# A change to a kernel

A Trainium2 kernel in Tile. Each change is traced through the code before it is run; then its result is given, and at the end why.

## The inputs

From the reference program:

~~~python
D_MODEL = 1024
BATCH = 1
SEQ = 1024
DEPTH = 1
HEAD_DIM = 64
D_MIX = D_MODEL
N_HEADS_A = (D_MIX // 2) // HEAD_DIM
N_KV_A = 2
N_HEADS_B = (D_MIX // 2) // HEAD_DIM
DILATED_CONFIGS = ((128, 1), (512, 4), (2048, 16))
Q_BLOCK = 128
GRID_W = 64
ROPE_THETA = 10000.0
D_FF = 2816
EPS = 1e-6
NEG_INF = -1e30
A_Q = N_HEADS_A * HEAD_DIM
A_KV = N_KV_A * HEAD_DIM
B_QKV = N_HEADS_B * HEAD_DIM
QKV_COLS = A_Q + 2 * A_KV + 3 * B_QKV
QKV_SPLITS = (A_Q, A_Q + A_KV, A_Q + 2 * A_KV, A_Q + 2 * A_KV + B_QKV, A_Q + 2 * A_KV + 2 * B_QKV)
kernel_name = "hybrid_gqa_axial_dilated_macaron_block"
_drawn_inputs = setup_inputs
def setup_inputs(seed: int = 0) -> dict:
    key = jax.random.key(seed)
    ks = jax.random.split(key, 18)
    f32 = jnp.float32
    def w(k, shape, fan_in):
        return jax.random.normal(k, shape, f32) * (fan_in ** -0.5)
    def gain(k, dim):
        return 1.0 + 0.02 * jax.random.normal(k, (DEPTH, dim), f32)
    return {
        "x": jax.random.normal(ks[0], (BATCH, SEQ, D_MODEL), f32),
        "ffn1_pre_g": gain(ks[1], D_MODEL),
        "ffn1_post_g": gain(ks[2], D_MODEL),
        "ffn1_w_gate": w(ks[3], (DEPTH, D_MODEL, D_FF), D_MODEL),
        "ffn1_w_up": w(ks[4], (DEPTH, D_MODEL, D_FF), D_MODEL),
        "ffn1_w_down": w(ks[5], (DEPTH, D_FF, D_MODEL), D_FF),
        "mix_pre_g": gain(ks[6], D_MODEL),
        "mix_post_g": gain(ks[7], D_MODEL),
        "w_qkv": w(ks[8], (DEPTH, D_MODEL, QKV_COLS), D_MODEL),
        "q_norm_g": gain(ks[9], HEAD_DIM),
        "k_norm_g": gain(ks[10], HEAD_DIM),
        "w_out": w(ks[11], (DEPTH, D_MIX, D_MODEL), D_MIX),
        "ffn2_pre_g": gain(ks[12], D_MODEL),
        "ffn2_post_g": gain(ks[13], D_MODEL),
        "ffn2_w_gate": w(ks[14], (DEPTH, D_MODEL, D_FF), D_MODEL),
        "ffn2_w_up": w(ks[15], (DEPTH, D_MODEL, D_FF), D_MODEL),
        "ffn2_w_down": w(ks[16], (DEPTH, D_FF, D_MODEL), D_FF),
    }
def setup_inputs(seed=0):
    import zlib
    import numpy as np
    out = dict(_drawn_inputs(seed))
    spreads = {}
    factors = {'ffn1_pre_g': 2.892,
     'ffn1_post_g': 4.391,
     'mix_post_g': 11.377,
     'q_norm_g': 8.0,
     'k_norm_g': 8.0,
     'ffn2_pre_g': 20.014,
     'ffn2_post_g': 34.048}
    for name, (base, spread) in spreads.items():
        noise = np.random.default_rng([zlib.crc32(name.encode()), seed]).standard_normal(out[name].shape)
        drawn = base * np.exp(spread * noise) if base else spread * noise
        out[name] = __import__('jax').numpy.asarray(drawn.astype(out[name].dtype))
    for name, factor in factors.items():
        out[name] = (out[name] * factor).astype(out[name].dtype)
    return out
~~~

## The kernel

This version passes the check below. Lines that stand in the diff are not repeated here, as marked.

~~~python
import os
from contextlib import ExitStack
import numpy as np
import concourse.bass as bass
import concourse.tile as tile
from concourse import mybir
from concourse.masks import make_identity
from concourse._compat import with_exitstack
F32 = mybir.dt.float32
FR = mybir.dt.float32r
I32 = mybir.dt.int32
AF = mybir.ActivationFunctionType
OP = mybir.AluOpType
AX = mybir.AxisListType
PSUM = bass.MemoryType.PSUM
DRAM = bass.MemoryType.DRAM
S = 1024
D = 1024
DFF = 2816
# ... lines 20 to 31 stand in the diff
    ov = out[0].rearrange("(h u c) d -> c h u d", h=2, c=4)
    def xrow(v, T):
        return v[T // 2, T % 2]
    def f32(ap):
        return ap.bitcast(F32)
    def open_pool(name, **kw):
        kw.setdefault("bufs", 1)
        return tc.alloc_tile_pool(name=name, reuse_waits="tile", **kw)
    const = ctx.enter_context(tc.tile_pool(name="const", bufs=1))
    stat = ctx.enter_context(tc.tile_pool(name="stat", bufs=4))
# ... lines 42 to 48 stand in the diff
    def load_bcast(t, g, scale=None):
        SP.dma_start(t, bass.AP(tensor=g.tensor, offset=g.offset, ap=[[0, 128], [1, g.shape[-1]]]))
        if scale is not None:
            POOL.tensor_scalar(t, t, scale, 1.0, op0=OP.mult, op1=OP.mult)
        return t
    def rstd(ss, n, inv, pool=None):
        a, b, y, t = [(pool or stat).tile([128, n], F32, name="rs_" + c, **({"bufs": 2} if pool else {}))
                      for c in "abyt"]
        DVE.tensor_scalar(a, ss, inv, EPS, op0=OP.mult, op1=OP.add)
        DVE.tensor_scalar(y.bitcast(I32), a.bitcast(I32), 1, None, op0=OP.arith_shift_right)
        DVE.tensor_scalar(b, a, -0.5, None, op0=OP.mult)
        DVE.tensor_scalar(y.bitcast(I32), y.bitcast(I32), -1.0, float(0x5f3759df), op0=OP.mult, op1=OP.add)
        for _ in range(3):
            if n == 1:
                DVE.scalar_tensor_tensor(t, y, b, y, op0=OP.mult, op1=OP.mult)
            else:
                DVE.tensor_tensor(t, y, y, op=OP.mult)
                DVE.tensor_tensor(t, t, b, op=OP.mult)
            DVE.scalar_tensor_tensor(y, t, 1.5, y, op0=OP.add, op1=OP.mult)
        return y
    def rms_scale(src, junk):
        ss = stat.tile([128, 1], F32, name="ss")
        ACT.activation(junk, src, AF.Square, accum_out=ss)
        return rstd(ss, 1, 1.0 / D)
    def rms_scale2(srcs, junks):
        sp = stat.tile([128, 2], F32, name="ss2")
        ss = stat.tile([128, 1], F32, name="ss")
        for n, (src, junk) in enumerate(zip(srcs, junks)):
            ACT.activation(junk, src, AF.Square, accum_out=sp[:, n:n + 1])
        DVE.tensor_tensor(ss, sp[:, 0:1], sp[:, 1:2], op=OP.add)
        return rstd(ss, 1, 1.0 / D)
    def to_actT(T, xn, ps):
        for h in range(2):
            p = ps.tile([128, 4, 128], F32, name="tp")
            for j in range(4):
                k = 4 * h + j
                PE.transpose(out=p[:, j, :], in_=xn[:, 128 * k:128 * k + 128], identity=ident)
            ACT.activation(actT[:, HI, T, 4 * h:4 * h + 4, :], p, AF.Copy)
            DVE.tensor_tensor(actT[:, LO, T, 4 * h:4 * h + 4, :], p, f32(actT[:, HI, T, 4 * h:4 * h + 4, :]),
                              op=OP.subtract)
    def split(hi, lo, raw, eng=POOL):
        ACT.activation(hi, raw, AF.Copy)
        eng.tensor_tensor(lo, raw, f32(hi), op=OP.subtract)
    class Ffn:
        def __init__(self, wg, wu, wd, tag):
            self.wg, self.wu, self.wd, self.tag = wg[0], wu[0], wd[0], tag
            self.W, self.RAW, self.Dn, self.H = {}, {}, {}, {}
            self.last = None
        def open_gu(self):
            self.gu = open_pool("gu" + self.tag, bufs=3, side="right")
        def open_dn(self):
            self.dn = open_pool("dn" + self.tag, bufs=3)
        def open_raw(self, side):
            self.side = side
            self.raw = open_pool("raw" + self.tag, bufs=2, side=side)
        def load_gu(self, g, c=0, n=256):
            for s, w in ((0, self.wg), (1, self.wu)):
                if c == 0:
                    self.RAW[s, g] = self.raw.tile([128, 8, 256], F32, name="rawgu")
                SP.dma_start(self.RAW[s, g][:, :, c:c + n],
                             w[:, 256 * g + c:256 * g + c + n].rearrange("(k p) f -> p k f", p=128))
        def split_gu(self, i):
            for s in range(2):
                w = self.gu.tile([128, 2, 8, 128], FR, name="wgu")
                split(w[:, HI], w[:, LO], self.RAW[s, i // 2][:, :, 128 * (i % 2):128 * (i % 2) + 128])
                self.W[s, i] = w
        def load_dn(self, i):
            r = self.dn.tile([128, D], F32, name="rawdn", bufs=2)
            SP.dma_start(r, self.wd[128 * i:128 * i + 128, :])
            w = (self.last or self.dn).tile([128, 2, D], FR, name="wdn")
            split(w[:, HI], w[:, LO], r)
            self.Dn[i] = w
        def gu_mm(self, i, ps):
            h = (self.last or self.dn).tile([128, 2, NT, 128], FR, name="h")
            self.H[i] = h
            P = {}
            order = [(0, 0, 4), (0, 4, 4), (1, 0, 4), (1, 4, 4)]
            if i == 0:
                order = [(0, 0, 2), (1, 0, 2), (0, 2, 2), (1, 2, 2), (0, 4, 4), (1, 4, 4)]
            for s, t0, nt in order:
                half = t0 // 4
                if (s, half) not in P:
                    P[s, half] = ps.tile([128, 4, 128], F32, name=f"p{s}{half}")
                p = P[s, half]
                w = self.W[s, i]
                n = 0
                for k in range(8):
                    for a, b in PASSES:
                        PE.matmul(p[:, t0 % 4:t0 % 4 + nt, :], w[:, a, k, :], actT[:, b, t0:t0 + nt, k, :],
                                  start=(n == 0), stop=(n == 23))
                        n += 1
                if s == 1 and (t0 + nt) % 4 == 0:
                    sg = self.dn.tile([128, 4, 128], F32, name="sg", bufs=2)
                    ACT.activation(sg, P[0, half], AF.Silu)
                    DVE.tensor_tensor(sg, sg, P[1, half], op=OP.mult)
                    hv = h[:, HI, 4 * half:4 * half + 4, :]
                    ACT.activation(hv, sg, AF.Copy)
                    DVE.tensor_tensor(h[:, LO, 4 * half:4 * half + 4, :], sg, f32(hv), op=OP.subtract)
        def dn_mm(self, chunks, T, y, ps):
            for dh in range(2):
                p = ps.tile([128, 512], F32, name="pd")
                n = 0
                for i in chunks:
                    for a, b in PASSES:
                        PE.matmul(p, self.H[i][:, a, T, :], self.Dn[i][:, b, 512 * dh:512 * dh + 512],
                                  start=(n == 0), stop=(n == 3 * len(chunks) - 1))
                        n += 1
                yv = y[:, T, 512 * dh:512 * dh + 512]
                if chunks[0] == 0:
                    ACT.activation(yv, p, AF.Copy)
                else:
                    DVE.tensor_tensor(yv, yv, p, op=OP.add)
        def run(self, y, psg, psd):
            for i in range(NF):
                g = i // 2
                if i % 2 == 0 and g + 1 < NF // 2:
                    self.load_gu(g + 1)
                if i + 1 < NF:
                    self.split_gu(i + 1)
                if i == NF - 1:
                    self.raw.release()
                    self.last = open_pool("last" + self.tag, side=self.side)
                if i > 0:
                    self.load_dn(i)
                self.gu_mm(i, psg)
                if i % 2 == 0 and 2 <= i < NF - 2:
                    for T in range(NT):
                        self.dn_mm((i - 2, i - 1), T, y, psd)
        def tail(self, T, y, psd):
            self.dn_mm(tuple(range(NF - 4, NF)), T, y, psd)
    f1 = Ffn(f1_g, f1_u, f1_d, "1")
    ypool = open_pool("y1", side="right")
    y = ypool.tile([128, NT, D], F32, name="y")
    f1.open_gu()
    gp = open_pool("gains1")
    f1.open_dn()
    f1.open_raw("left")
    with tc.tile_pool(name="id0", bufs=1) as idp:
        id0 = idp.tile([128, 128], F32, name="id0")
        make_identity(nc, id0)
        DVE.tensor_copy(identr, id0)
    for T in range(NT):
        SP.dma_start(y[:, T, :], xrow(xv, T))
        if T == 0:
            g_pre = load_bcast(gp.tile([128, D], F32, name="gB"), f1_pre)
        if T == 1:
            f1.load_gu(0, 0, 128)
    f1.load_gu(0, 128, 128)
    psd = open_pool("psd", bufs=2, space=PSUM)
    psg = open_pool("psg", space=PSUM)
    for T in range(NT):
        if T == 2:
            f1.split_gu(0)
        if T % 2 == 0:
            xn2 = f1.dn.tile([128, 2, D], F32, name="h")
        xn = xn2[:, T % 2, :]
        junk = f1.dn.tile([128, D], F32, name="rawdn", bufs=2)
        r = rms_scale(y[:, T, :], junk)
        if T % 2 == 0 or T < 2:
            DVE.scalar_tensor_tensor(xn, y[:, T, :], r, g_pre, op0=OP.mult, op1=OP.mult)
        else:
            ACT.activation(xn, y[:, T, :], AF.Copy, scale=r)
            POOL.tensor_tensor(xn, xn, g_pre, op=OP.mult)
        to_actT(T, xn, psd)
    f1.load_dn(0)
    f1.run(y, psg, psd)
    psg.release()
    f1.gu.release()
    COLS = [1792, 2048, 512, 0, 256, 768, 1024, 1280, 1536]
    WQ = {}
    def load_q_raw(j, pool):
        raw = pool.tile([128, 8, 256], F32, name="rawq")
        c = COLS[j]
        for kk in range(2):
            SP.dma_start(raw[:, 4 * kk:4 * kk + 4, :],
                         w_qkv[0][512 * kk:512 * kk + 512, c:c + 256].rearrange("(k p) f -> p k f", p=128))
        return raw
    def split_q(j, pool, raw):
        w = pool.tile([128, 2, 8, 256], FR, name="wq")
        WQ[j] = w
        for kk in range(2):
            split(w[:, HI, 4 * kk:4 * kk + 4, :], w[:, LO, 4 * kk:4 * kk + 4, :], raw[:, 4 * kk:4 * kk + 4, :])
    def qkv_mm(j, T, ps):
        p = ps.tile([128, 256], F32, name="pq", bufs=3)
        n = 0
        for k in range(8):
            for a, b in PASSES:
# ... lines 236 to 243 stand in the diff
    raw1 = load_q_raw(1, wq1)
    gm = []
    for n in range(2):
        t_ = f1.dn.tile([128, 512], F32, name="sg", bufs=2)
        gm.append(load_bcast(t_, mix_pre[:, 512 * n:512 * n + 512]))
    psq = open_pool("psq", space=PSUM)
    def halves(ap):
# ... lines 251 to 257 stand in the diff
            yt = y[:, T, :]
            r = rms_scale2(halves(yt), junk2(psq))
            xr = f1.dn.tile([128, D], F32, name="rawdn", bufs=2)
            SP.dma_start(xr, xrow(xv, T))
            DVE.scalar_tensor_tensor(yt, yt, r, g_post, op0=OP.mult, op1=OP.mult)
            POOL.tensor_tensor(yt, yt, xr, op=OP.add)
            SP.dma_start(x1d[T], yt)
        if 0 <= t - 1 < NT:
            T = t - 1
            yt = y[:, T, :]
            r = rms_scale2(halves(yt), junk2(psq))
            for yh, gh in zip(halves(yt), gm):
# ... lines 270 to 281 stand in the diff
    f1.dn.release()
    gp.release()
    wqm = open_pool("wqm", bufs=2)
    split_q(1, wqm, raw1)
    wq1.release()
    ypool.release()
    setA = [None, open_pool("setA1", side="right")]
    setA[0] = open_pool("setA0", side="right")
    tmp = open_pool("tmpq", bufs=2)
    psq = open_pool("psq2", bufs=2, space=PSUM)
    def rawq(j):
        return load_q_raw(j, RAWP)
    RAWP = open_pool("rawq")
    nxt = rawq(2)
    tabB = tmp.tile([128, NT, 2, 32], F32, name="tabB", bufs=1)
    SP.dma_start(tabB, rope_b)
    TAB = {}
    for nm, g, sc in (("k", kg, None), ("q", qg, 0.125)):
        gt = load_bcast(tmp.tile([128, HD], F32, name="gt"), g, sc)
        tv = tmp.tile([128, NT, 2, HD], F32, name="tab" + nm, bufs=1)
        SP.dma_start(tv, rope_a)
        cc, ss_ = tv[:, :, 0, :], tv[:, :, 1, :]
        POOL.tensor_tensor(cc, cc, gt[:, None, :].to_broadcast([128, NT, HD]), op=OP.mult)
        for hf in range(2):
            for rc in range(2):
                o = 32 * rc + 16 * hf
                s = 32 * rc + 16 * (1 - hf)
                POOL.tensor_tensor(ss_[:, :, o:o + 16], ss_[:, :, o:o + 16],
                                   gt[:, None, s:s + 16].to_broadcast([128, NT, 16]), op=OP.mult)
        TAB[nm] = (cc, ss_)
    SETA = []
    for g in range(2):
# ... lines 314 to 336 stand in the diff
        DVE.tensor_reduce(ss[:, T0:T0 + 4, :], jk.rearrange("p t (h f) -> p t h f", f=HD), axis=AX.X, op=OP.add)
    def a_rope(T, nm, ra, nh, rs):
        cc, ss_ = TAB[nm]
        xs = ra[:, T, 0:64 * nh].rearrange("p (h f) -> p h f", f=HD)
        t2 = tmp.tile([128, 256], F32, name="t2")[:, :64 * nh].rearrange("p (h f) -> p h f", f=HD)
        for hf in range(2):
            for rc in range(2):
                o = 32 * rc + 16 * hf
                s = 32 * rc + 16 * (1 - hf)
                POOL.tensor_tensor(t2[:, :, o:o + 16], xs[:, :, s:s + 16],
                                   ss_[:, T, None, o:o + 16].to_broadcast([128, nh, 16]), op=OP.mult)
        POOL.tensor_tensor(xs, xs, cc[:, T, None, :].to_broadcast([128, nh, HD]), op=OP.mult)
        DVE.tensor_tensor(xs, xs, t2, op=OP.add)
        DVE.tensor_tensor(xs, xs, rs[:, T, :, None].to_broadcast([128, nh, HD]), op=OP.mult)
        return xs
    def post_q(T, g, ra, rs):
        xo = a_rope(T, "q", ra, 4, rs)
        qs = tmp.tile([128, 4, 128], FR, name="qs")
        ACT.activation(qs[:, :, 0:64], xo, AF.Copy)
        DVE.tensor_tensor(qs[:, :, 64:128], xo, f32(qs[:, :, 0:64]), op=OP.subtract)
        p = psq.tile([128, 4, 128], F32, name="pt")
        for h in range(4):
            PE.transpose(out=p.bitcast(FR)[:, h, :], in_=qs[:, h, :], identity=identr)
        ACT.activation(SETA[g][0][:, :, 128 * T:128 * T + 128], p, AF.Copy)
    def post_k(T, ra, rs):
        xo = a_rope(T, "k", ra, 2, rs)
        ks = tmp.tile([128, 2, 2, 2, 64], FR, name="qs")
        xb = xo[:, :, None, :].to_broadcast([128, 2, 2, 64])
        ACT.activation(ks[:, :, 0], xb, AF.Copy)
        DVE.tensor_tensor(ks[:, :, 1], xb, f32(ks[:, :, 0]), op=OP.subtract)
        p = psq.tile([128, 4, 128], F32, name="pt")
        for h in range(2):
            for a in range(2):
                PE.transpose(out=p.bitcast(FR)[:, 2 * h + a, :],
                             in_=ks[:, h, a].rearrange("p d f -> p (d f)"), identity=identr)
        for g in range(2):
            DVE.tensor_copy(SETA[g][1][:, :, 128 * T:128 * T + 128], p[:, 2 * g:2 * g + 2, :])
    def post_v(ra):
        for g in range(2):
# ... lines 376 to 384 stand in the diff
        if 2 <= j <= 4:
            ra = tmp.tile([128, NT, 256], F32, name="ra")
            nh = 2 if j == 2 else 4
# ... lines 388 to 411 stand in the diff
    wqm.release()
    at = open_pool("attn", bufs=2)
    psA = open_pool("psA", bufs=2, space=PSUM)
    def col(ap, T):
        return ap[:, 128 * T:128 * T + 128]
    def normalize(P, w, l):
        il = stat.tile([128, 1], F32, name="il")
        DVE.reciprocal(il, l)
        POOL.tensor_scalar(P[:, 0:w], P[:, 0:w], il, 1.0, op0=OP.mult, op1=OP.mult)
    def scores_a(S, h, T):
        qT, kT, V = S
        sp = psA.tile([128, 1024], F32, name="sp")
        for half in range(2):
            for a in range(2):
                PE.matmul(sp[:, 512 * half:512 * half + 512], col(qT[:, h, :], T),
                          kT[:, a, 512 * half:512 * half + 512], start=(a == 0), stop=(a == 1))
        m = stat.tile([128, 1], F32, name="mx")
        l = stat.tile([128, 1], F32, name="lx")
        P = at.tile([128, 1024], F32, name="P", bufs=3)
        DVE.tensor_reduce(m, sp, axis=AX.X, op=OP.max, negate=True)
        ACT.activation(P, sp, AF.Exp, bias=m, scale=1.0, accum_out=l)
        normalize(P, 1024, l)
        return P
    def scores_b(S, T):
        qT, kT, V = S
        c, h = T // 2, T % 2
        sp = psA.tile([128, 1024], F32, name="sp")
        i0, i1 = 4 * (1 - h) + c, 8 + h
        q = qT[:, 4 * h + c, :]
        for a in range(2):
# ... lines 442 to 463 stand in the diff
            lv = pt[:, LO, b0:b0 + n, 128 * e:128 * e + 128]
            ACT.activation(hv, p[:, 0:n, :], AF.Copy)
            DVE.tensor_tensor(lv, p[:, 0:n, :], f32(hv), op=OP.subtract)
    def finish(o, head, Ts):
        b0 = 64 * (head % 2)
        t1 = at.tile([64, 256], F32, name="ot1")
        ACT.activation(t1, o[64:128, :], AF.Copy)
        t2 = at.tile([128, 256], F32, name="ot2")
        DVE.tensor_tensor(t2[b0:b0 + 64], o[0:64, :], t1, op=OP.add)
        tv = t2[b0:b0 + 64].rearrange("p (t f) -> p t f", t=2)
        hv = actT[b0:b0 + 64, HI, Ts, head // 2, :]
        lv = actT[b0:b0 + 64, LO, Ts, head // 2, :]
        POOL.tensor_scalar(hv, tv, 1.0, 1.0, op0=OP.mult, op1=OP.mult)
# ... lines 477 to 483 stand in the diff
                PE.matmul(o, V[:, k, :], pt[:, a, k, :], start=(n == 0), stop=(n == 15))
                n += 1
        finish(o, head, slice(T, T + 2))
# ... lines 487 to 493 stand in the diff
                PE.matmul(o, V[:, blk, :], pt[:, a, k, :], start=(n == 0), stop=(n == 9))
                n += 1
        for e in range(2):
            blk = 4 * (1 - h) + c + e
            for va, pa in PASSES:
                PE.matmul(o[0:64, 128 * e:128 * e + 128], V[:, blk, 64 * va:64 * va + 64],
                          pt[:, pa, 4, 128 * e:128 * e + 128], start=False, stop=(va == 1), skip_group_check=True)
# ... lines 501 to 546 stand in the diff
    for head in range(8, 16):
        UN += [(head, 2 * c + h, c % 2) for h in range(2) for c in range(4)]
    SB, PTt, PP = {}, {}, {}
    N = len(UN)
    y2 = None
    for i in range(N + 3):
        if i < N:
            head, T, e = UN[i]
            if head < 8:
                PP[i] = scores_a(SETA[head // 4], head % 4, T)
            else:
                PP[i] = scores_b(SB[head], T)
        if 0 <= i - 2 < N:
            head, T, e = UN[i - 2]
            if e == 0:
                PTt[i - 2] = at.tile([128, 2, 8, 256], FR, name="PT")
            transposes(PP.pop(i - 2), PTt[i - 2 - e], e, 8 if head < 8 else 6)
        if 0 <= i - 3 < N:
            head, T, e = UN[i - 3]
            if e == 1:
                if head < 8:
                    pv_a(SETA[head // 4], PTt.pop(i - 4), head, T - 1)
                else:
                    pv_b(SB[head], PTt.pop(i - 4), head, T - 2)
# ... lines 571 to 588 stand in the diff
    f2 = Ffn(f2_g, f2_u, f2_d, "2")
    f2.open_gu()
    f2.open_raw("right")
    gp = open_pool("gains2")
    wo = open_pool("wo")
    WO = []
    for c in range(8):
        w = wo.tile([128, 2, D], FR, name=f"wo{c}")
        split(w[:, HI], w[:, LO], y[:, c, :], POOL if c % 2 else DVE)
        WO.append(w)
    g_mo = load_bcast(y[:, 6, :], mix_post)
    g_pre = load_bcast(y[:, 7, :], f2_pre)
    f2.load_gu(0)
    pso = open_pool("pso", bufs=2, space=PSUM)
    ZT = {}
    for t in range(NT + 2):
        if t < NT:
            T = t
            xr = y[:, T % 2, :]
            SP.dma_start(xr, x1d[T])
            p = pso.tile([128, 1024], F32, name="pz")
            for dh in range(2):
                n = 0
                for c in range(8):
                    for a, b in PASSES:
                        PE.matmul(p[:, 512 * dh:512 * dh + 512], actT[:, a, T, c, :],
                                  WO[c][:, b, 512 * dh:512 * dh + 512], start=(n == 0), stop=(n == 23))
                        n += 1
            z = y[:, 2 + T % 4, :]
            ZT[T] = z
            r = rms_scale2(halves(p), junk2(pso))
            DVE.scalar_tensor_tensor(z, p, r, g_mo, op0=OP.mult, op1=OP.mult)
            POOL.tensor_tensor(z, z, xr, op=OP.add)
            SP.dma_start(x2d[T], z)
        if 0 <= t - 1 < NT:
            T = t - 1
            z = ZT[T]
            r = rms_scale2(halves(z), junk2(pso))
            DVE.scalar_tensor_tensor(z, z, r, g_pre, op0=OP.mult, op1=OP.mult)
        if 0 <= t - 2 < NT:
            if t == 2:
                f2.split_gu(0)
            to_actT(t - 2, ZT[t - 2], pso)
    pso.release()
    wo.release()
    g_post = load_bcast(gp.tile([128, D], F32, name="gB"), f2_post, 0.5)
    f2.open_dn()
    psd = open_pool("psd2", bufs=2, space=PSUM)
    psg = open_pool("psg2", space=PSUM)
    f2.load_dn(0)
    f2.run(y, psg, psd)
    psg.release()
    psj = open_pool("psj", space=PSUM)
    for T in range(NT):
        xr = f2.dn.tile([128, D], F32, name="rawdn", bufs=2)
        SP.dma_start(xr, x2d[T])
        f2.tail(T, y, psd)
        yt = y[:, T, :]
        r = rms_scale2(halves(yt), junk2(psj))
        for n in range(2):
            yh = yt[:, 512 * n:512 * n + 512]
            DVE.scalar_tensor_tensor(yh, yh, r, g_post[:, 512 * n:512 * n + 512], op0=OP.mult, op1=OP.mult)
            (DVE if T >= NT - 1 else POOL).tensor_tensor(yh, yh, xr[:, 512 * n:512 * n + 512], op=OP.add)
            if T >= NT - 1:
                SP.dma_start(xrow(ov, T)[:, 512 * n:512 * n + 512], yh)
        if T < NT - 1:
            SP.dma_start(xrow(ov, T), yt)
    psj.release()
    psd.release()
    f2.dn.release()
    gp.release()
    f2.last.release()
    f2.gu.release()
    ypool.release()
def _positions():
    p = np.arange(S)
    return 4 * (p % 256) + p // 256
def _rope(pos, dim):
    f = np.power(10000.0, (-np.arange(0, dim, 2, dtype=np.float32) / np.float32(dim)).astype(np.float64))
    ang = (pos.astype(np.float32)[:, None] * f.astype(np.float32)[None, :]).astype(np.float64)
    c, s = np.cos(ang).astype(np.float32), np.sin(ang).astype(np.float32)
    return np.concatenate([c, c], -1), np.concatenate([-s, s], -1)
def _constants():
    t = _positions()
    rc, rs = _rope(t // 64, HD // 2)
    cc, cs = _rope(t % 64, HD // 2)
    a = np.stack([np.concatenate([rc, cc], -1), np.concatenate([rs, cs], -1)], 1)
    b = np.stack([z[:, 32:] for z in _rope(t, HD)], 1)
    def lay(z):
        return np.ascontiguousarray(z.reshape(NT, 128, 2, -1).transpose(1, 0, 2, 3)).astype(np.float32)
    def count(d, own):
        n = np.zeros(d.shape, np.int64)
        for w, dil in ((128, 1), (512, 4), (2048, 16)):
# ... lines 682 to 698 stand in the diff
def kernel(**inputs):
    import concourse.bacc as _bacc
    from concourse.bass_utils import run_bass_kernel_spmd as _run
# ... lines 702 to 708 stand in the diff
    args.append(nc.dram_tensor("out_0_dram", (1, S, D), F32, kind="ExternalOutput").ap())
    with tile.TileContext(nc) as tc:
        tile_macaron_block(tc, *args)
    r = _run(nc, [arrays], core_ids=[0])
    return r.results[0]["out_0_dram"]
~~~

## The check

Each version is built for the chip and then run in the instruction-level simulator with its race detector on. The run must end, and the outputs must be finite and agree with the reference within bounds. A version can fail by a data race, a semaphore race, a deadlock, NaN or inf, wrong values, a read of memory that it has not written, or a refusal by the build. The simulator fills memory that was never written with NaN and refuses most reads of bytes that still belong to an earlier tile. Tile gives a tile its slot at its first write; tiles of one tag take their slots in the order in which the code first writes them, while other ready work may be reordered; a deadlock over slots is found when the kernel is built. The race detector takes semaphore waits and drains, with what follows from them, as order. Queue order serves between TensorE's matmuls and transposes, except in the row-tile case below; on another engine it does not order a compute instruction's write after an earlier compute instruction's read, whatever the distance. It also counts as data races, when nothing orders them, two engines on one PSUM bank and 32-partition quadrant, reads included; two matmuls from different row tiles of one tiling mode into one bank and quadrant; and two Pool instructions in which different Q7 cores both read or both write the same 16 partitions, the cores being counted from each operand's start partition. A wait on an engine's compute instruction covers its earlier compute instructions. Most reads of SBUF or PSUM bytes last written under another tensor's name are refused, padding included.

## Change 1, to the kernel above

~~~diff
--- before.py
+++ after.py
@@ -20,12 +20,13 @@
 NF = DFF // 128
 HD = 64
 NT = S // 128
+LAG = 1
 EPS = 1e-6
 HI, LO = 0, 1
 PASSES = ((HI, HI), (HI, LO), (LO, HI))
 @with_exitstack
 def tile_macaron_block(ctx, tc, x, f1_pre, f1_post, f1_g, f1_u, f1_d, mix_pre, mix_post, w_qkv,
-                       qg, kg, w_out, f2_pre, f2_post, f2_g, f2_u, f2_d, rope_a, rope_b, mask_s, mask_r, out):
+                       qg, kg, w_out, f2_pre, f2_post, f2_g, f2_u, f2_d, rope_a, rope_b, mask, out):
     nc = tc.nc
     PE, ACT, DVE, POOL, SP = nc.tensor, nc.scalar, nc.vector, nc.gpsimd, nc.sync
     xv = x[0].rearrange("(h u c) d -> c h u d", h=2, c=4)
@@ -42,7 +43,8 @@
     dram = ctx.enter_context(tc.tile_pool(name="scratch", bufs=1, space=DRAM))
     x1d = dram.tile([NT, 128, D], F32, name="x1d")
     x2d = dram.tile([NT, 128, D], F32, name="x2d")
-    bqd = dram.tile([3, 128, NT, 512], F32, name="bqd")
+    qkd = dram.tile([2, 8, 128, 8, 128], F32, name="qkd")
+    vd = dram.tile([8, 128, 8, 128], F32, name="vd")
     identr = const.tile([128, 128], FR, name="identr")
     actT = const.tile([128, 2, NT, 8, 128], FR, name="actT")
     ident = f32(identr)
@@ -236,8 +238,12 @@
                 PE.matmul(p, actT[:, a, T, k, :], WQ[j][:, b, k, :], start=(n == 0), stop=(n == 23))
                 n += 1
         return p
-    def store_b(kind, half, T, st):
-        SP.dma_start(bqd[kind, :, T, 256 * half:256 * half + 256], st)
+    def store_v(half, T, p, pool):
+        st = pool.tile([128, 4, 128], FR, name="vst", bufs=2)
+        p4 = p.rearrange("p (h f) -> p h f", h=4)
+        ACT.activation(st[:, :, 0:64], p4, AF.Copy)
+        DVE.tensor_tensor(st[:, :, 64:128], p4, f32(st[:, :, 0:64]), op=OP.subtract)
+        SP.dma_start(vd[4 * half:4 * half + 4, :, 4 * (T % 2) + T // 2, :].rearrange("h p f -> p h f"), f32(st))
     wq1 = open_pool("wq1", side="right")
     g_post = load_bcast(gp.tile([128, D], F32, name="gB"), f1_post, 0.5)
     split_q(0, wq1, load_q_raw(0, wq1))
@@ -251,7 +257,7 @@
         return [ap[:, 0:512], ap[:, 512:1024]]
     def junk2(ps):
         return [ps.tile([128, 512], F32, name="junk", bufs=1) for _ in range(2)]
-    for t in range(NT + 3):
+    for t in range(NT + 5):
         if t < NT:
             T = t
             f1.tail(T, y, psd)
@@ -270,12 +276,9 @@
                 DVE.scalar_tensor_tensor(yh, yh, r, gh, op0=OP.mult, op1=OP.mult)
         if 0 <= t - 2 < NT:
             to_actT(t - 2, y[:, t - 2, :], psd)
-        if 0 <= t - 3 < NT:
-            T = t - 3
-            p = qkv_mm(0, T, psq)
-            st = wq1.tile([128, 256], F32, name="st", bufs=2)
-            ACT.activation(st, p, AF.Copy)
-            store_b(2, 0, T, st)
+        if 0 <= t - 5 < NT:
+            T = t - 5
+            store_v(0, T, qkv_mm(0, T, psq), wq1)
     psq.release()
     psd.release()
     f1.last.release()
@@ -314,23 +317,30 @@
         SETA.append((setA[g].tile([128, 4, 1024], FR, name="aq"), setA[g].tile([128, 2, 1024], FR, name="ak"),
                      setA[g].tile([128, NT, 128], FR, name="av")))
     def evac_b(j, T, p):
-        kind, half = (2, 1) if j == 1 else divmod(j - 5, 2)
-        st = tmp.tile([128, 256], F32, name="st", bufs=3)
-        if kind == 2:
-            ACT.activation(st, p, AF.Copy)
-        else:
-            sc = 0.125 if kind == 0 else 1.0
-            t2 = tmp.tile([128, 256], F32, name="t2")
-            p4, s4, t4 = [z.rearrange("p (h e f) -> p h e f", h=4, e=2) for z in (p, st, t2)]
-            for hf in range(2):
-                DVE.scalar_tensor_tensor(s4[:, :, hf, :], p4[:, :, hf, :], sc,
-                                         tabB[:, T, None, 0, :].to_broadcast([128, 4, 32]),
-                                         op0=OP.mult, op1=OP.mult)
-                DVE.scalar_tensor_tensor(t4[:, :, hf, :], p4[:, :, 1 - hf, :], sc if hf else -sc,
-                                         tabB[:, T, None, 1, :].to_broadcast([128, 4, 32]),
-                                         op0=OP.mult, op1=OP.mult)
-            POOL.tensor_tensor(st, st, t2, op=OP.add)
-        store_b(kind, half, T, st)
+        kind, half = divmod(j - 5, 2)
+        sc = 0.125 if kind == 0 else 1.0
+        st = tmp.tile([128, 256], F32, name="st", bufs=2)
+        t2 = tmp.tile([128, 256], F32, name="t2")
+        p4, s4, t4 = [z.rearrange("p (h e f) -> p h e f", h=4, e=2) for z in (p, st, t2)]
+        for hf in range(2):
+            DVE.scalar_tensor_tensor(s4[:, :, hf, :], p4[:, :, hf, :], sc,
+                                     tabB[:, T, None, 0, :].to_broadcast([128, 4, 32]),
+                                     op0=OP.mult, op1=OP.mult)
+            DVE.scalar_tensor_tensor(t4[:, :, hf, :], p4[:, :, 1 - hf, :], sc if hf else -sc,
+                                     tabB[:, T, None, 1, :].to_broadcast([128, 4, 32]),
+                                     op0=OP.mult, op1=OP.mult)
+        POOL.tensor_tensor(st, st, t2, op=OP.add)
+        return st
+    def post_b(j, T, st):
+        kind, half = divmod(j - 5, 2)
+        qs = tmp.tile([128, 4, 128], FR, name="qs")
+        split(qs[:, :, 0:64], qs[:, :, 64:128], st.rearrange("p (h f) -> p h f", h=4))
+        p = psq.tile([128, 4, 128], F32, name="pt")
+        for h in range(4):
+            PE.transpose(out=p.bitcast(FR)[:, h, :], in_=qs[:, h, :], identity=identr)
+        so = tmp.tile([128, 4, 128], FR, name="vst")
+        ACT.activation(so, p, AF.Copy)
+        SP.dma_start(qkd[kind, 4 * half:4 * half + 4, :, 4 * (T % 2) + T // 2, :].rearrange("h p f -> p h f"), f32(so))
     def head_ss(ra, nh, ss, T0):
         jk = psq.tile([128, 4, 256], F32, name="jk", bufs=1)[:, :, 0:64 * nh]
         ACT.activation(jk, ra[:, T0:T0 + 4, 0:64 * nh], AF.Square)
@@ -376,9 +386,12 @@
             V = SETA[g][2]
             src = ra[:, :, 128 + 64 * g:192 + 64 * g]
             split(V[:, :, 0:64], V[:, :, 64:128], src)
-    pend = None
+    todo = []
+    step = 0
+    def drain(lag):
+        while todo and todo[0][0] + lag <= step:
+            todo.pop(0)[1]()
     for j in range(1, 9):
-        cur, pend = pend, None
         if j + 1 < 9:
             split_q(j + 1, wqm, nxt)
             nxt = rawq(j + 2) if j + 2 < 9 else None
@@ -388,24 +401,27 @@
             ss = tmp.tile([128, NT, nh], F32, name="ssA")
         for T in range(NT):
             p = qkv_mm(j, T, psq)
-            if 2 <= j <= 4:
+            step += 1
+            if j == 1:
+                store_v(1, T, p, tmp)
+            elif j <= 4:
                 ACT.activation(ra[:, T, :], p, AF.Copy)
                 if T % 4 == 3:
                     head_ss(ra, nh, ss, T - 3)
             else:
-                evac_b(j, T, p)
-            if cur is not None:
-                cur(T)
+                todo.append((step, lambda j=j, T=T, st=evac_b(j, T, p): post_b(j, T, st)))
+            drain(LAG)
         if 2 <= j <= 4:
             rs = rstd(ss.rearrange("p t h -> p (t h)"), NT * nh, 1.0 / HD, tmp).rearrange("p (t h) -> p t h", h=nh)
-            if j == 2:
-                def pend(T, ra=ra, rs=rs):
-                    post_k(T, ra, rs)
+            for T in range(NT):
+                if j == 2:
+                    todo.append((step + T, lambda T=T, ra=ra, rs=rs: post_k(T, ra, rs)))
                     if T == 0:
-                        post_v(ra)
-            else:
-                def pend(T, ra=ra, rs=rs, g=j - 3):
-                    post_q(T, g, ra, rs)
+                        todo.append((step + T, lambda ra=ra: post_v(ra)))
+                else:
+                    todo.append((step + T, lambda T=T, ra=ra, rs=rs, g=j - 3: post_q(T, g, ra, rs)))
+    step += 100
+    drain(0)
     psq.release()
     RAWP.release()
     tmp.release()
@@ -442,22 +458,18 @@
             PE.matmul(sp[:, 0:512], q, kT[:, a, 4 * h:4 * h + 4, :], start=(a == 0), stop=(a == 1))
         for a in range(2):
             PE.matmul(sp[:, 512:768], q, kT[:, a, i0:i1 + 1:i1 - i0, :], start=(a == 0), stop=(a == 1))
-        m2 = stat.tile([128, 2], F32, name="mx2")
         m = stat.tile([128, 1], F32, name="mx")
         l = stat.tile([128, 1], F32, name="lx")
         P = at.tile([128, 1024], F32, name="P", bufs=3)
-        DVE.tensor_tensor_reduce(P[:, 0:512], sp[:, 0:512], mS[:, 3 - c:7 - c, :].rearrange("p c b -> p (c b)"),
-                                 1.0, -3.0e38, op0=OP.add, op1=OP.max, accum_out=m2[:, 0:1])
-        DVE.tensor_tensor_reduce(P[:, 512:768], sp[:, 512:768], mR[:, 4 * h + c, :],
-                                 1.0, -3.0e38, op0=OP.add, op1=OP.max, accum_out=m2[:, 1:2])
-        DVE.tensor_scalar(m, m2[:, 0:1], m2[:, 1:2], -1.0, op0=OP.max, op1=OP.mult)
-        ACT.activation(P[:, 0:768], P[:, 0:768], AF.Exp, bias=m, scale=1.0, accum_out=l)
+        DVE.tensor_tensor_reduce(P[:, 0:768], sp[:, 0:768], mB[:, 4 * h + c, :], -1.0, 3.0e38,
+                                 op0=OP.add, op1=OP.min, accum_out=m)
+        ACT.activation(P[:, 0:768], P[:, 0:768], AF.Exp, bias=m, scale=-1.0, accum_out=l)
         normalize(P, 768, l)
         return P
     def transposes(P, pt, e, nb):
         for b0 in range(0, nb, 4):
             n = min(4, nb - b0)
-            p = psA.tile([128, 4, 128], F32, name="pt")
+            p = psA.tile([128, 4, 128], F32, name="pt", bufs=3)
             for j in range(n):
                 PE.transpose(out=p[:, j, :], in_=col(P, b0 + j), identity=ident)
             hv = pt[:, HI, b0:b0 + n, 128 * e:128 * e + 128]
@@ -477,7 +489,7 @@
         POOL.tensor_tensor(lv, tv, f32(hv), op=OP.subtract)
     def pv_a(S, pt, head, T):
         V = S[2]
-        o = psA.tile([128, 256], F32, name="po")
+        o = psA.tile([128, 256], F32, name="po", bufs=1)
         n = 0
         for k in range(8):
             for a in range(2):
@@ -487,7 +499,7 @@
     def pv_b(S, pt, head, T):
         V = S[2]
         c, h = T // 2, T % 2
-        o = psA.tile([128, 256], F32, name="po")
+        o = psA.tile([128, 256], F32, name="po", bufs=1)
         n = 0
         for k, blk in [(k, 4 * h + k) for k in range(4)] + [(5, 8 + h)]:
             for a in range(2):
@@ -501,46 +513,24 @@
         finish(o, head, slice(T, T + 3, 2))
     def prep_b(head):
         hb = head - 8
-        c = 64 * hb
         qT = bt.tile([128, 8, 128], FR, name="bqT")
         kT = bt.tile([128, 2, 10, 128], FR, name="bkT")
         V = bt.tile([128, 10, 128], FR, name="bV")
-        nat = []
-        for n_, nm in enumerate(("bq", "bk", "bv")):
-            z = bt.tile([128, NT, 64], F32, name=nm, bufs=1)
-            SP.dma_start(z, bqd[n_, :, :, c:c + 64])
-            nat.append(z)
-        vx = bt.tile([128, 2, 64], F32, name="bvx", bufs=1)
+        SB[head] = (qT, kT, V)
+        SP.dma_start(f32(qT), qkd[0, hb])
+        for a in range(2):
+            for dup in range(2):
+                SP.dma_start(f32(kT[64 * dup:64 * dup + 64, a, 0:8, :]), qkd[1, hb, 64 * a:64 * a + 64])
+        SP.dma_start(f32(V[:, 0:8, :]), vd[hb])
         for h in range(2):
             u0 = 0 if h == 0 else 96
             for cc in range(4):
-                SP.dma_start(vx[32 * cc:32 * cc + 32, h, :], bqd[2, u0:u0 + 32, 2 * cc + 1 - h, c:c + 64])
-        vb = V[:, 0:8, :].rearrange("p (h c) f -> p c h f", h=2)
-        vn = nat[2].rearrange("p (c h) f -> p c h f", h=2)
-        split(vb[:, :, :, 0:64], vb[:, :, :, 64:128], vn)
-        split(V[:, 8:10, 0:64], V[:, 8:10, 64:128], vx)
+                SP.dma_start(f32(V[32 * cc:32 * cc + 32, 8 + h, :]), vd[hb, u0:u0 + 32, 4 * (1 - h) + cc, :])
+        yield
         for h in range(2):
-            qn = nat[0][:, h::2, :]
-            qs = bt.tile([128, 4, 128], FR, name="bqs", bufs=1)
-            split(qs[:, :, 0:64], qs[:, :, 64:128], qn)
-            p = psA.tile([128, 4, 128], F32, name="pt")
-            for t in range(4):
-                PE.transpose(out=p.bitcast(FR)[:, t, :], in_=qs[:, t, :], identity=identr)
-            ACT.activation(qT[:, 4 * h:4 * h + 4, :], p, AF.Copy)
-            kn = nat[1][:, h::2, None, :].to_broadcast([128, 4, 2, 64])
-            khi = bt.tile([128, 4, 2, 64], FR, name="bkh", bufs=1)
-            klo = bt.tile([128, 4, 2, 64], FR, name="bkl", bufs=1)
-            split(khi, klo, kn)
-            u0 = 0 if h == 1 else 96
-            for a, kk in ((HI, khi), (LO, klo)):
-                p = psA.tile([128, 4, 128], F32, name="pt")
-                for t in range(4):
-                    PE.transpose(out=p.bitcast(FR)[:, t, :], in_=kk[:, t].rearrange("p d f -> p (d f)"),
-                                 identity=identr)
-                (DVE.tensor_copy if a else (lambda o_, i_: ACT.activation(o_, i_, AF.Copy)))(
-                    kT[:, a, 4 * h:4 * h + 4, :], p)
-                DVE.tensor_copy(kT[:, a, 9 - h, :].rearrange("p (c i) -> p c i", c=4), p[:, :, u0:u0 + 32])
-        return qT, kT, V
+            u0 = 0 if h == 0 else 96
+            POOL.tensor_copy(kT[:, :, 8 + h, :].rearrange("p a (c i) -> p a c i", c=4),
+                             f32(kT[:, :, 4 * (1 - h):8 - 4 * h, u0:u0 + 32]))
     UN = []
     for head in range(8):
         UN += [(head, T, T % 2) for T in range(NT)]
@@ -571,18 +561,20 @@
         if i == 4 * 8 + 3:
             setA[0].release()
             bt = open_pool("bt", bufs=2)
-            mS = bt.tile([128, 7, 128], F32, name="mS", bufs=1)
-            SP.dma_start(mS, mask_s)
-            mR = bt.tile([128, 8, 256], F32, name="mR", bufs=1)
-            SP.dma_start(mR, mask_r)
+            mB = bt.tile([128, 8, 768], F32, name="mB", bufs=1)
+            SP.dma_start(mB, mask)
         if i == 8 * 8 + 3:
             setA[1].release()
             ypool = open_pool("y2", side="right")
             y = ypool.tile([128, NT, D], F32, name="y")
             for c in range(8):
                 SP.dma_start(y[:, c, :], w_out[0][128 * c:128 * c + 128, :])
-        if i >= 56 and i % 8 == 4 and 8 <= i // 8 + 1 < 16:
-            SB[i // 8 + 1] = prep_b(i // 8 + 1)
+        hn = i // 8 + 1
+        if 8 <= hn < 16:
+            if i % 8 == 0:
+                prep = prep_b(hn)
+            if i % 8 in (0, 4):
+                next(prep, None)
     psA.release()
     bt.release()
     at.release()
@@ -682,17 +674,17 @@
             n += (d % dil == 0) & (d <= w // 2 // dil * dil)
         return np.where((n > 0) & own, np.log(np.maximum(n, 1)), -1e30).astype(np.float32)
     u = np.arange(128)
-    ms = count(np.abs(4 * (u - u[:, None, None]) + np.arange(-3, 4)[:, None]), True)
-    mr = np.empty((128, 8, 256), np.float32)
+    k = np.arange(4)[:, None]
+    m = np.empty((128, 8, 768), np.float32)
     for h in range(2):
         for c in range(4):
+            t = m[:, 4 * h + c]
+            t[:, 0:512] = count(np.abs(4 * (u - u[:, None, None]) + k - c), True).reshape(128, 512)
             o = (128 if h == 0 else -128) + u
-            mr[:, 4 * h + c, 0:128] = count(np.abs(4 * (o - u[:, None])), True)
+            t[:, 512:640] = count(np.abs(4 * (o - u[:, None])), True)
             o = (128 if h == 0 else -32) + np.arange(32)
-            cc = np.arange(4)[:, None]
-            d = np.abs(4 * (o - u[:, None, None]) + cc - c)
-            mr[:, 4 * h + c, 128:256] = count(d, cc != c).reshape(128, 128)
-    return lay(a), lay(b), ms, mr
+            t[:, 640:768] = count(np.abs(4 * (o - u[:, None, None]) + k - c), k != c).reshape(128, 128)
+    return lay(a), lay(b), m
 _INS = ["x", "ffn1_pre_g", "ffn1_post_g", "ffn1_w_gate", "ffn1_w_up", "ffn1_w_down", "mix_pre_g", "mix_post_g",
         "w_qkv", "q_norm_g", "k_norm_g", "w_out", "ffn2_pre_g", "ffn2_post_g", "ffn2_w_gate", "ffn2_w_up",
         "ffn2_w_down"]
@@ -702,7 +694,7 @@
     nc = _bacc.Bacc("TRN2", target_bir_lowering=False, num_devices=1)
     arrays, args = {}, []
     items = [(n, np.ascontiguousarray(inputs[n])) for n in _INS]
-    items += list(zip(("rope_a", "rope_b", "mask_s", "mask_r"), _constants()))
+    items += list(zip(("rope_a", "rope_b", "mask"), _constants()))
     for name, a in items:
         arrays[f"in_{name}_dram"] = a
         args.append(nc.dram_tensor(f"in_{name}_dram", a.shape, mybir.dt.from_np(a.dtype), kind="ExternalInput").ap())
~~~

### Trace

1. The diff, hunk by hunk.
 - Constants: `LAG = 1`; one `mask` argument replaces two.
 - DRAM: `bqd` becomes `qkd` [2,8,128,8,128] and `vd` [8,128,8,128].
 - `store_v` replaces `store_b`: tag `vst` (2 bufs, 2048 B each), ACT and DVE read `p`, then an SP store.
 - First pipeline: `NT + 5`, V projection at `t - 5`.
 - `evac_b`: q/k only, tag `st` from 3 bufs to 2, returns `st`. New `post_b`: tags `qs`, `pt`, `vst`.
 - The `pend` scheme becomes the list `todo` with `step` and `drain`.
 - `scores_b`: one reduce over 768 columns, negated.
 - PSUM: `pt` 3 bufs, `po` 1 buf.
 - `prep_b`: a generator that loads from `qkd` and `vd`; the ring of `kT` comes from a Pool copy.
 - Main loop: `mB`; prep at i%8 in (0, 4). Host masks merged.

2. Space in the first pipeline. `actT` 65536, `identr` 512, `stat` nine tags × 4 × 32 = 1152, `y` 32768, gains 4096, `dn1` 8192+24576+24576+4096 = 61440, `last1` 16384, `wq1` 16384+8192+4096 = 28672. The sum is 210560. The Trainium skill's SBUF page gives about 208 KiB usable, 212992 B. It fits.

3. Layout of the DRAM copies. The block index is `4 * (T % 2) + T // 2`. For T = 2c+h it is 4h+c, which is what `q = qT[:, 4 * h + c, :]` reads. Columns 1792 and 2048 are V halves 0 and 1; j=5,6 give kind 0 and j=7,8 give kind 1. After the transpose, rows 0-63 are hi and 64-127 lo. `qkd[1, hb, 64 * a:64 * a + 64]` goes to both 64-partition halves, as the old duplicated `khi`/`klo` did.

4. The ring. For h=0 the copy takes blocks 4:8 at u0=0 into block 8; for h=1 blocks 0:4 at u0=96 into block 9. The old code wrote block `9 - h` from half h with the same u0. V ring: old T = 2cc+1-h is new block 4(1-h)+cc. They agree, and the bytes of `kT` blocks 0:8 are written by the four DMAs before the `yield`.

5. The `todo` queue: does FIFO order keep each entry near its step? Four values of j precede j=5, so step is 32 when j=4 ends. The line `todo.append((step + T, ... post_q(T, g, ra, rs)))` leaves (32,q0), (33,q1), up to (39,q7).
 - j=3, first trip, step 17: the list holds (16,k0), (16,v), (17,k1). `todo[0][0] + lag <= step` pops k0 and v. The last trip, step 24, pops k7. Nothing is appended by trips of j=3 or j=4, so this part holds.
 - j=5, T=0, step 33: `todo.append((step, lambda j=j, T=T, st=evac_b(j, T, p): post_b(j, T, st)))` runs `evac_b` at once, since it is a default argument, and puts b0 behind q7. The drain pops q0 only, as 33+1 > 33 for q1.
 - T=1, step 34: st(b1) is written, q1 popped.
 - T=2, step 35: st(b2) is to be written, q2 popped.
 - T=7, step 40: q7 popped (39+1), then b0 to b6.
 So eight `st` tiles, b0 to b7, have their first writes in the code before the first reader in `post_b(b0)` apart from their own additions.

6. Can two slots carry that? `st = tmp.tile([128, 256], F32, name="st", bufs=2)`. st(b0) and st(b1) take both. st(b2) can be written only when st(b0) is released, and its last readers are the two instructions of `split(qs[:, :, 0:64], qs[:, :, 64:128], st...)` in `post_b(b0)`. Those stand later in the code, which is not yet a deadlock, because other ready work may be reordered. The question is whether the split can become ready.

7. What `post_b(b0)` needs. It writes a tile of tag `qs`. Tiles of a tag are first written in code order, so qs(q0) to qs(q7) come first. qs(q7) needs `xo` from `a_rope(q7)`, which needs its `t2` tile. Tag `t2` has two slots and is shared with `evac_b`. Its code order is b0, q0, b1, q1, b2, q2, b3, q3, and so on to b7, q7.
 - t2(b2) may not be written ahead of st(b2): both DVE instructions read the one bank of pq(b2), a pair that Tile keeps in code order, and its reader `POOL.tensor_tensor(st, st, t2, op=OP.add)` also needs st(b2).
 - t2(q2) stands behind t2(b2) in the order of the tag.
 - t2(b3) stands behind t2(q2), and also behind st(b3), which follows st(b2).
 - So t2(q3) is not written either. q2 through q7 cannot rope, and qs(q2) to qs(q7) are never written.

8. The circle: st(b2) waits for the read of st(b0); that read writes qs(b0), behind qs(q7); qs(q7) needs t2(q7), behind t2(b2); t2(b2) is written only after st(b2). Does reordering break it? The tag orders are fixed, t2(b2) follows st(b2) by the order of the two DVE reads of pq(b2), st(b2) needs one of the two `st` slots whatever the schedule, and every other link is a data dependency. If the DVE keeps code order, st(b2) blocks even earlier. Matmuls pile up as well: pq(b2), pq(b3) and pq(b4) fill the three `pq` slots. No schedule escapes.

9. Did the former code have this? There `evac_b` had no deferred reader: `store_b` followed in the same call, so `st` was freed each trip, and `cur(T)` ran the rope independently. The deferral together with FIFO placement behind q1 to q7 is new.

10. Remaining places. Softmax: out = -(s+mask), min gives -max, and exp(-out + m) is exp(s+mask-max), provided the scale applies after the addition; the Trainium skill does not say. PSUM in attention: `sp` 4, `pt` 3, `po` 1 banks, 8 in all. The projection loop uses `pq` 3, `pt` 2, `jk` 2, so 7.

11. Space with y2: `stat`, `actT` and `identr` 67200; `attn` 12288+32768+2048+2048 = 49152; `bt` 8192+20480+10240+24576 = 63488; y 32768. The sum is 212608, about 200 B under the usable space.

12. `prep_b(10)` at i=72 writes V into the slot of head 8, whose last `pv_b` is at i=74. That store waits for the release, and nothing of head 8 depends on it, so no cycle forms there. DMA-written `f32(qT)` is later read by PE as float32r; whether a builder rule objects is not settled by the printed lines. The source values were already rounded into an FR tile.

13. Weighing. The slot cycle of steps 5 to 8 holds on every schedule and is met while the builder assigns slots, before any value is computed. The open points on the reduce's scale and the float32r operand are only possible and would come later or not at all. The forecast is a deadlock over `st`, `t2` and `qs` at j=5, found when the kernel is built.

Verdict before the run: it deadlocks (chance of passing: 4 in 100).

### Result

The version deadlocked.

~~~text
DeadlockException: Deadlock detected!
Tile rawq_7083 (needed by I-7084, InstDMACopy from kernel.py::225) is waiting for a slot of tag 'rawq' (without tag= or offset=, a tile's tag is its name) of pool 'rawq' (bufs=1); all of that tag's slots are held by rawq_6606.
Tile wq_7078 (needed by I-7079, InstActivation from kernel.py::92) is waiting for a slot of tag 'wq' (without tag= or offset=, a tile's tag is its name) of pool 'wqm' (bufs=2); all of that tag's slots are held by wq_6224, wq_6601.
Tile st_6732 (needed by I-6734, InstTensorScalarPtr from kernel.py::326) is waiting for a slot of tag 'st' (without tag= or offset=, a tile's tag is its name) of pool 'tmpq' (bufs=2); all of that tag's slots are held by st_6634, st_6683.
Tile pq_6854 (needed by I-6855, InstMatmult from kernel.py::238) is waiting for a slot of tag 'pq' (without tag= or offset=, a tile's tag is its name) of pool 'psq2' (bufs=3); all of that tag's slots are held by pq_6707, pq_6756, pq_6805.
If the tiles on a line above must be live at the same time, raise bufs= for their tag or give some of them another tag.
  line 702, in kernel: with tile.TileContext(nc) as tc:
~~~

## Trying a fix

Step 8 found this circle: st_6732 is st(b2), with st_6634 and st_6683 being b0 and b1; pq_6854 waits behind three held `pq` slots. `rawq_7083` and `wq_7078` are downstream. A repair can drain by due step, so b0 follows q1, keeping the deferral and two slots.

~~~diff
--- before.py
+++ after.py
@@ -390,4 +390,5 @@
     step = 0
     def drain(lag):
+        todo.sort(key=lambda entry: entry[0])
         while todo and todo[0][0] + lag <= step:
             todo.pop(0)[1]()
~~~

The stable sort puts b0, due 33, behind q1 and ahead of q2. Step 34 therefore drains q1 and b0 before st(b2) is written at step 35, so two `st` slots suffice and `t2` alternates. No bytes are added. What the deadlock may have hidden remains: the scale in the reduce, and float32r operands filled by DMA. Chance of passing: 80 in 100.

The patched version passed the check.

The run confirms that draining by due step removes the deadlock, and that the space total, the -1.0 scale and the DMA-filled float32r operands pass this check; the patched version was not run on a chip. The sort cures the fault. The pops of q0 to q7 keep their steps and each `post_b` gets the one-step lag that `LAG` asks for, so the deferral, both `st` slots and every other part of the change stay.

## Why change 1 failed

The deciding rule is stated in the check: tiles of one tag are first written in code order, within its `bufs` slots, however the other ready work is reordered. Before the change `evac_b` ended in `store_b`, so no reader of an `st` tile was deferred, and `cur(T)` ran the rope in the same trip. The build stops at this point, so no program reaches a chip.

The trace in hindsight. Steps 5 to 8 decided it: the late position of `b0`, two `st` slots, and the way round through `qs` and `t2`. The circle holds. The message does not list `t2` or `qs`, so that middle part of the circle rests on the code; its `pq` line matches the pile-up in step 8. The patched version keeps the scale of -1.0 in the reduce and the DMA-written `f32(qT)`, which settles the doubts of steps 10 and 12 for this check.

To carry over. When work is deferred through a queue that tests only its head, list the keys in append order across the phase change, and count how many tiles are written before their first deferred reader is popped against that tag's `bufs`. A count above `bufs` is not yet a deadlock, because ready work may be reordered; it is one where the reader that would free a slot itself waits, through data or the order of another tag, for work that needs a later tile of the full tag.
